# A change to a kernel

A Trainium2 kernel in raw Bass for eight cores. Each change is traced through the code before it is run; then its result is given, and at the end why.

## The inputs

From the reference program:

~~~python
D_MODEL = 1024
BATCH = 8
SEQ = 2048
DEPTH = 2
N_META = 16
D_A = D_MODEL // 2
D_B = D_MODEL // 2
CONV_A_WIDTH = 31
POOL_WINDOWS = (2, 4, 8, 16)
N_POOL = len(POOL_WINDOWS)
POOL_C = D_B // N_POOL
D_IN_AB = 2 * D_A + D_B
D_C = D_MODEL
CONV_C_WIDTH = 3
D_IN_C = 3 * D_C
D_FF = 2816
CONV_F_WIDTH = 3
DEEPNORM_ALPHA = (2.0 * DEPTH) ** 0.25
DEEPNORM_BETA = (8.0 * DEPTH) ** -0.25
LN_EPS = 1e-5
N_EVEN = (DEPTH + 1) // 2
N_ODD = DEPTH // 2
kernel_name = "hybrid_conformer_pool_shortconv_encoder"
def setup_inputs(seed: int = 0) -> dict:
    key = jax.random.key(seed)
    ks = iter(jax.random.split(key, 40))
    nrm = lambda shape, s: jax.random.normal(next(ks), shape, jnp.float32) * s
    d = D_MODEL
    return {
        "x": nrm((BATCH, SEQ, d), 1.0),
        "meta_tokens": nrm((N_META, d), 1.0),
        "w_in_ab": nrm((N_EVEN, d, D_IN_AB), d ** -0.5),
        "b_in_ab": nrm((N_EVEN, D_IN_AB), 0.02),
        "conv_a_w": nrm((N_EVEN, CONV_A_WIDTH, D_A), CONV_A_WIDTH ** -0.5),
        "conv_a_b": nrm((N_EVEN, D_A), 0.02),
        "norm_a_g": 1.0 + nrm((N_EVEN, D_A), 0.05),
        "norm_a_b": nrm((N_EVEN, D_A), 0.02),
        "pool_w": nrm((N_EVEN, N_POOL, POOL_C, POOL_C), POOL_C ** -0.5),
        "pool_scale": 1.0 + nrm((N_EVEN, D_B), 0.1),
        "w_out_ab": nrm((N_EVEN, D_A + D_B, d), (D_A + D_B) ** -0.5 * DEEPNORM_BETA),
        "b_out_ab": nrm((N_EVEN, d), 0.02),
        "w_in_c": nrm((N_ODD, d, D_IN_C), d ** -0.5),
        "b_in_c": nrm((N_ODD, D_IN_C), 0.02),
        "conv_c_w": nrm((N_ODD, CONV_C_WIDTH, D_C), CONV_C_WIDTH ** -0.5),
        "conv_c_b": nrm((N_ODD, D_C), 0.02),
        "w_out_c": nrm((N_ODD, D_C, d), D_C ** -0.5 * DEEPNORM_BETA),
        "b_out_c": nrm((N_ODD, d), 0.02),
        "mix_ln_g": 1.0 + nrm((DEPTH, d), 0.05),
        "mix_ln_b": nrm((DEPTH, d), 0.02),
        "ffn_w_up": nrm((DEPTH, d, 2 * D_FF), d ** -0.5),
        "ffn_b_up": nrm((DEPTH, 2 * D_FF), 0.02),
        "ffn_conv_w": nrm((DEPTH, CONV_F_WIDTH, D_FF), CONV_F_WIDTH ** -0.5),
        "ffn_conv_b": nrm((DEPTH, D_FF), 0.02),
        "ffn_w_down": nrm((DEPTH, D_FF, d), D_FF ** -0.5 * DEEPNORM_BETA),
        "ffn_b_down": nrm((DEPTH, d), 0.02),
        "ffn_ln_g": 1.0 + nrm((DEPTH, d), 0.05),
        "ffn_ln_b": nrm((DEPTH, d), 0.02),
    }
~~~

## The kernel

This version passes the check below. Parts that the changes do not touch are left out, as marked.

~~~python
import sys
import numpy as np
from contextlib import ExitStack
import concourse.bass as bass
import concourse.mybir as mybir
from concourse.bass_utils import run_bass_kernel_spmd
F32 = mybir.dt.float32
BF16 = mybir.dt.bfloat16
AF = mybir.ActivationFunctionType
ALU = mybir.AluOpType
D = 1024
NCH = 8
SEQ = 2048
NMETA = 16
T = SEQ + NMETA
TT = 344
NT = 6
HT = 3 * TT
TW = 348
CUT = {"m0": 1032, "f0": 1031, "m1": 1030, "f1": 1029}
ENDS = {"f0": 1032, "m1": 1031, "f1": 1030}
# ... lines 22 to 25 left out
    B = CUT[stage]
    return [(0, TT), (TT, 2 * TT), (2 * TT, B), (B, HT + TT), (HT + TT, HT + 2 * TT), (HT + 2 * TT, T)]
def in_tiles(stage):
    B = ENDS[stage]
# ... lines 30 to 32 left out
    return [i for i in range(NSEG) if POINTS[i] < b and POINTS[i + 1] > a]
DFF = 2816
NFC = 22
# ... lines 36 to 43 stand in the diff
]
PCOL = {}
_c = 0
# ... lines 47 to 49 left out
NPCOL = _c
DCOL = {"hbg": 0, "hbv": 4, "ag": 8, "cc": 8 + 32, "eps": 8 + 64, "w1b": 8 + 65}
NDCOL = 8 + 65 + 44
GA_M0IN, GA_M0OUT, GA_F0UP, GA_M1IN, GA_M1OUT, GA_F1UP = 0, 6, 10, 32, 44, 48
NGA = 70
def _vec_cols(v):
    v = np.asarray(v, np.float32).reshape(-1, 128)
    return np.ascontiguousarray(v.T)
# ... lines 58 to 69 stand in the diff
        _vec_cols(f("mix_ln_b")), _vec_cols(f("ffn_b_up")), _vec_cols(f("ffn_conv_w")),
        _vec_cols(f("ffn_conv_b")), _vec_cols(f("ffn_b_down")), _vec_cols(f("ffn_ln_g")),
        _vec_cols(f("ffn_ln_b")),
    ], axis=1)
# ... lines 74 to 97 left out
    wA = np.stack(groups, 0)
# ... lines 99 to 105 left out
    wB = np.stack(slabs, 0)
    poolw = np.ascontiguousarray(f("pool_w")[0].transpose(1, 0, 2))
    ctab = np.zeros((128, 256), np.float32)
# ... lines 109 to 111 left out
        base = 128 + g * 32
# ... lines 113 to 123 left out
    meta = f("meta_tokens")
    xts = []
# ... lines 126 to 132 stand in the diff
        self.eng, self.fn, self.reads, self.writes, self.dma = eng, fn, tuple(reads), tuple(writes), dma
        self.deps = []
        self.signal = False
        self.sigval = 0
        self.waits = []
class Sched:
# ... lines 139 to 143 left out
    def op(self, eng, fn, reads=(), writes=(), dma=None):
        touched = set(reads) | set(writes)
        if self.pending and not self.in_deferred:
            last = -1
            for i, it in enumerate(self.pending):
                if it[1] & touched:
                    last = i
            if last >= 0:
                items = self.pending[:last + 1]
                del self.pending[:last + 1]
                self._run(items)
        o = Op(eng, fn, reads, writes, dma)
        o.tag = sys._getframe(1).f_lineno
        self.ops.append(o)
        return o
# ... lines 159 to 169 left out
    def pe_unit(self):
        if self.in_deferred or not self.pending:
            return
        for it in self.pending:
            it[0] -= 1
        due = [i for i, it in enumerate(self.pending) if it[0] <= 0]
        if not due:
            return
        last = max(due)
        items = self.pending[:last + 1]
        del self.pending[:last + 1]
        self._run(items)
    def flush(self):
        items = self.pending[:]
        del self.pending[:]
        self._run(items)
    def analyze(self):
# ... lines 187 to 234 left out
        for o in self.ops:
# ... lines 236 to 240 left out
            wd = waited[o.eng]
            for key, v in need.items():
                if v > wd.get(key, 0):
                    wd[key] = v
                    o.waits.append((key, v))
        return cnt
    def sem_keys(self):
        keys = []
        for o in self.ops:
            k = o.dma if o.dma is not None else (o.eng if o.signal else None)
            if k is not None and k not in keys:
                keys.append(k)
        return keys
    def emit(self, eng, handle, sems):
        for o in self.ops:
            if o.eng != eng:
                continue
            held = o.waits[-1:] if eng in ("act", "dve") and o.fn is not None else []
            for key, v in o.waits[:len(o.waits) - len(held)]:
                handle.wait_ge(sems[key], v)
            inst = o.fn(handle)
            for key, v in held:
                inst.wait_op(sems[key], v, "sem-ge")
            if o.dma is not None:
                inst.then_inc(sems[o.dma], 16)
            elif o.signal:
                inst.then_inc(sems[eng], 1)
# ... lines 268 to 276 left out
def build(n_stages=4, max_ops=None):
    nc = bass.Bass("TRN2", target_bir_lowering=False, dynamic_dma_scratch_size=8192)
    S = Sched()
    es = ExitStack()
    def dram(name, shape, kind):
        return nc.dram_tensor(name, shape, F32, kind=kind).ap()
    xT = dram("xT", [128, NCH, T], "ExternalInput")
    pt_d = dram("pt", [128, NPCOL], "ExternalInput")
    wA = dram("wA", [NGA, 128, 8, 256], "ExternalInput")
# ... lines 286 to 291 stand in the diff
    hb = sb("hb", [128, NCH, T], BF16)
    hr = sb("hr", [128, NCH, T], F32)
    HW = T - min(CUT.values())
    ARENA_E = NFC * HW
    arena = sb("arena", [128, ARENA_E], BF16)
    ringA = sb("ringA", [128, 4, 8, 256], BF16)
    RB_SLOTS = 3
    ringB = sb("ringB", [128, RB_SLOTS, NFC, 128], BF16)
    PT = sb("PT", [128, NPCOL], F32)
    DT = sb("DT", [128, NDCOL], F32)
    CT = sb("CT", [128, 128], F32)
    ident = sb("ident", [128, 128], BF16)
    negI = sb("negI", [128, 4, 128], BF16)
    ones8 = sb("ones8", [128, 128], BF16)
    ones4 = sb("ones4", [128, 128], BF16)
    poolw = sb("poolw_sb", [128, 4, 128], BF16)
    zz = sb("zz", [128, 2, NCH, TW], BF16)
    zb = zz[:, 0]
    zsq = zz[:, 1]
    ZZ_KEYS = [("zb", c) for c in range(NCH)] + [("zsq", c) for c in range(NCH)]
    st = sb("st", [128, 1, 2, TW], F32)
    NTF = 4
    tf = sb("tf", [128, NTF, 352], F32)
    GW = HW + 3
    gb2 = sb("gb2", [128, 2, GW], BF16)
    cb2 = sb("cb2", [128, 2, HW + 1], F32)
    gsave = sb("gsave", [128, NFC], BF16)
    pbuf = sb("pbuf", [128, 2, TT], BF16)
    etmp = sb("etmp", [128, 2, 8], F32)
    ps = [es.enter_context(nc.psum_tensor(f"ps{i}", [128, 512], F32)) for i in range(8)]
# ... lines 322 to 345 stand in the diff
    def dcol(name, idx=0):
        c = DCOL[name] + idx
# ... lines 348 to 350 left out
    def bank():
        b = state["bank"]
        state["bank"] = (b + 1) % NGBANK
        return ps[b], ("ps", b)
    def tfslot():
        i = state["tf"]
        state["tf"] = (i + 1) % NTF
        return tf[:, i, :], ("tf", i)
# ... lines 359 to 361 left out
        return pbuf[:, i, :], ("pb", i)
    ring = {"a_next": 0, "b_next": 0}
# ... lines 364 to 373 stand in the diff
        for h in range(2):
            for i in range(4):
# ... lines 376 to 406 left out
    def b_slab(expect):
# ... lines 408 to 410 left out
        b_prefetch(n + RB_SLOTS - 1)
        s = n % RB_SLOTS
# ... lines 413 to 421 stand in the diff
        return [("hr", c, i) for i in segs(a, b)]
    def mm_hb(pe, bk, wslot, c0, a, b):
        inst = None
        for kc in range(8):
            inst = pe.matmul(bk[:, 0:b - a], wslot[:, kc, c0:c0 + 128], hb[:, kc, a:b],
                             start=(kc == 0), stop=(kc == 7))
        return inst
# ... lines 429 to 497 stand in the diff
                for c in range(nch):
                    inst = pe.matmul(bm[:, 0:n], ones[:, :], zbv[:, zo + c, 0:n], start=(c == 0), stop=(c == nch - 1))
                for c in range(nch):
                    inst = pe.matmul(be[:, 0:n], ones[:, :], zqv[:, zo + c, 0:n], start=(c == 0), stop=(c == nch - 1))
# ... lines 502 to 516 left out
        def piece0():
            p0a()
# ... lines 519 to 528 stand in the diff
            if c == nch - 1 and it.get("after"):
                it["after"]()
# ... lines 531 to 534 left out
        if split:
            piece0.parts = [p0a, p0b, p0c]
# ... lines 537 to 546 stand in the diff
            nch = it["nch"]
            touched = set(ZZ_KEYS) | {k for ks in it["keys"] for k in ks} | set(it["outs"])
            if i + 1 < len(items):
                touched |= {k for ks in items[i + 1]["keys"] for k in ks}
            p0, A, B, C = ln_pieces(it, split=True)
            steps = [[f] for f in p0.parts] if split0 else [[p0]]
            n0 = len(steps)
            for k in range(nch + 2):
                ops = []
                if k < nch:
                    ops.append(A[k])
                if 0 <= k - 1 < nch:
                    ops.append(B[k - 1])
                if 0 <= k - 2 < nch:
                    ops.append(C[k - 2])
                steps.append(ops)
# ... lines 563 to 616 stand in the diff
        if ln_idx in (0, 2):
            gname, bname, li = "mix_ln_g", "mix_ln_b", ln_idx // 2
        else:
            gname, bname, li = "ffn_ln_g", "ffn_ln_b", ln_idx // 2
        src = lambda c: hr[:, c, a:b]
        keys = [hr_keys(c, a, b) for c in range(NCH)]
        def epi(c):
            if span is not None:
                S.op("act", lambda e: e.activation(out=hr[:, c, a:b], in_=hr[:, c, a:b], func=AF.Identity,
                                                   bias=pcol(bname, li * 8 + c), scale=pcol(gname, li * 8 + c)),
                     reads=keys[c] + ["PT"], writes=keys[c])
                if c % 2 and span[1] == T:
                    store(c - 1, c + 1)
            elif final:
                S.op("dve", lambda e: e.tensor_scalar(out=hr[:, c, a:b], in0=hr[:, c, a:b],
                                                        scalar1=pcol(gname, li * 8 + c), scalar2=pcol(bname, li * 8 + c),
                                                        op0=ALU.mult, op1=ALU.add),
                     reads=keys[c] + ["PT"], writes=keys[c])
            else:
                S.op("act", lambda e: e.activation(out=hb[:, c, a:b], in_=hr[:, c, a:b], func=AF.Identity,
                                                     bias=pcol(bname, li * 8 + c), scale=pcol(gname, li * 8 + c)),
                     reads=keys[c] + ["PT"], writes=[("hb", i) for i in segs(a, b)])
                S.op("dve", lambda e: e.tensor_scalar(out=hr[:, c, a:b], in0=hr[:, c, a:b],
                                                        scalar1=dcol("ag", ln_idx * 8 + c), scalar2=dcol("cc", ln_idx * 8 + c),
                                                        op0=ALU.mult, op1=ALU.add),
                     reads=keys[c] + ["DT"], writes=keys[c])
        def store(c0=0, c1=NCH):
            o0 = max(a, NMETA)
            S.op("sp", lambda e: e.dma_start(out=outT[:, c0:c1, o0 - NMETA:b - NMETA], in_=hr[:, c0:c1, o0:b]),
# ... lines 646 to 655 stand in the diff
            for t in tiles:
                a, b = otl[t]
                n = b - a
                for ocl in range(2):
# ... lines 660 to 671 stand in the diff
            if not scale_todo:
# ... lines 673 to 699 stand in the diff
                    S.op("pe", lambda pe, bg_=bg_, a=a, b=b, wslot=wslot: mm_hb(pe, bg_, wslot, 0, a, b),
                         reads=[wk] + hb_keys(a, b), writes=[kg])
# ... lines 702 to 704 left out
                    vh, kvh = tfslot()
                    S.op("act", lambda e, bg_=bg_, th=th, n=n, j=j: e.activation(out=th[:, 0:n], in_=bg_[:, 0:n], func=AF.Tanh,
                                                                                bias=dcol("hbg", j), scale=0.5),
                         reads=[kg, "DT"], writes=[kth])
# ... lines 709 to 720 stand in the diff
                    n = b - a
                    for jl in range(2):
                        j = 2 * i + jl
                        bu, ku = bank()
                        S.op("pe", lambda pe, bu=bu, a=a, b=b, wslot=wslot, jl=jl: mm_hb(pe, bu, wslot, jl * 128, a, b),
                             reads=[wk] + hb_keys(a, b), writes=[ku])
                        S.op("act", lambda e, bu=bu, n=n, j=j, a=a: e.activation(out=ubuf[:, j, col(a):col(a) + n], in_=bu[:, 0:n],
# ... lines 728 to 770 stand in the diff
                    wd = 2 ** (g + 1)
                    bA, kA = bank()
                    def taps(pe, bA=bA, g=g, wd=wd, a=a):
                        inst = None
# ... lines 775 to 785 left out
                    for edge in (0, 1):
# ... lines 787 to 800 left out
                        S.op("dve", lambda e, pb=pb, e0=e0, et=et: e.tensor_tensor(
                            out=pb[:, e0:e0 + 8], in0=pb[:, e0:e0 + 8], in1=et, op=ALU.add),
                            reads=[kp, ke], writes=[kp])
                    def part2(pb=pb, kp=kp, g=g, a=a, t=t):
# ... lines 805 to 839 stand in the diff
             reads=kbuf + kcb + ["PT"], writes=kcb)
        S.op("dve", lambda e: e.scalar_tensor_tensor(out=cb[:, 0:n], in0=buf[:, 2:n + 2], scalar=w2, in1=cb[:, 0:n],
                                                     op0=ALU.mult, op1=ALU.add),
             reads=kbuf + kcb + ["PT"], writes=kcb)
    def stage_ffn(l, h):
# ... lines 845 to 847 left out
        lo, hi = otl[0][0], otl[2][1]
        nh = hi - lo
        tiles = [h * 3 + i for i in range(3)]
        ga0 = GA_F0UP if l == 0 else GA_F1UP
        cw = lambda k, j: pcol("ffn_conv_w", (l * 3 + k) * 22 + j)
        if l == 0 and h == 0:
# ... lines 854 to 860 stand in the diff
            x = j % 2
            gb = gb2[:, x, :]
            cb, kcb = cbs[j % 3]
# ... lines 864 to 866 left out
            for i in range(3):
# ... lines 868 to 871 left out
                S.op("act", lambda e, i=i, a=a, n=n: e.activation(
                    out=gb[:, a - lo + 1:a - lo + 1 + n], in_=ps[i][:, 0:n], func=AF.Identity,
                    bias=pcol("ffn_b_up", l * 44 + j), scale=1.0),
                    reads=[("ps", i), "PT"], writes=[("g2", x, i)])
# ... lines 876 to 882 stand in the diff
            taps(gb, cb, nh, cw(0, j), cw(2, j), [("g2", x, y) for y in range(5)], kcb)
            if h == 0:
# ... lines 885 to 901 left out
                    reads=[("ps", 3 + i), "PT"] + kcb, writes=[("hid", j, tiles[i])])
                S.pe_unit()
        final = (n_stages == 2 * l + 2)
# ... lines 905 to 1023 left out
    def stage_m1(h):
        otl = out_tiles("m1")[3 * h:3 * h + 3]
        itl = in_tiles("m1")[3 * h:3 * h + 3]
        lo, hi = otl[0][0], otl[2][1]
# ... lines 1028 to 1035 left out
        tiles = [h * 3 + i for i in range(3)]
# ... lines 1037 to 1078 left out
        for ii in range(4):
# ... lines 1080 to 1084 left out
            wslot, wk = a_group(GA_M1IN + 8 + ii)
            b_unit(2 * ii, 0, wslot, wk)
            m1_taps(2 * ii + 1)
            b_unit(2 * ii + 1, 1, wslot, wk)
# ... lines 1089 to 1102 stand in the diff
    a_prefetch(0)
    for c in range(NCH):
        S.op("pool", lambda e, c=c: e.dma_start(out=hb[:, c, XS:T], in_=xT[:, c, XS:T], max_dma_last_dim=4096),
             writes=[("hbc", c, 1)], dma=("s_xb2", c))
        if c == 3:
            a_prefetch(1)
    S.op("pool", lambda e: e.dma_start(out=poolw[:, :, :], in_=poolw_d[:, :, :]), writes=["poolw"], dma="s_pw")
    for t in range(NT):
        a, b = t * TT, (t + 1) * TT
# ... lines 1112 to 1117 stand in the diff
    for g in range(4):
        S.op("dve", lambda e, g=g: e.tensor_scalar(out=negI[:, g, :], in0=ident[:, :], scalar1=-float(2 ** (g + 1) - 1),
# ... lines 1120 to 1135 left out
    for l in range(2):
        w1, up, cbi = PCOL["ffn_conv_w"] + (l * 3 + 1) * 22, PCOL["ffn_b_up"] + l * 44, PCOL["ffn_conv_b"] + l * 22
        d0 = DCOL["w1b"] + l * 22
        S.op("dve", lambda e, w1=w1, up=up, d0=d0: e.tensor_tensor(out=DT[:, d0:d0 + 22], in0=PT[:, w1:w1 + 22],
                                                                   in1=PT[:, up:up + 22], op=ALU.mult),
             reads=["PT"], writes=["DT"])
# ... lines 1142 to 1151 stand in the diff
    if n_stages >= 3:
        stage_m1(0)
# ... lines 1154 to 1160 left out
    n_out = sum(1 for o in S.ops if o.dma == "osem")
    if n_out:
        S.op("sp", lambda e: e.wait_ge(SEMS["osem"], 16 * n_out), reads=[], writes=[])
    S.analyze()
    SEMS = {}
    for k in S.sem_keys():
        SEMS[k] = es.enter_context(nc.semaphore("s_" + "_".join(str(x) for x in (k if isinstance(k, tuple) else (k,)))))
# ... lines 1168 to 1187 left out
    n_stages = int(inputs.pop("_n_stages", 4))
    max_ops = inputs.pop("_max_ops", None)
    shared, xts = host_layout(inputs)
    if (n_stages, max_ops) not in _CACHE:
# ... lines 1192 to 1195 left out
    outs = []
# ... lines 1197 to 1200 left out
~~~

## The check

Each version is built for the chip and then run in the instruction-level simulator with its race detector on. The run must end, and the outputs must be finite and agree with the reference within bounds. A version can fail by a data race, a semaphore race, a deadlock, NaN or inf, wrong values, a read of memory that it has not written, or a refusal by the build. The simulator fills memory that was never written with NaN and refuses most reads of bytes that still belong to an earlier tile.

## Change 1, to the kernel above

~~~diff
--- before.py
+++ after.py
@@ -36,8 +36,14 @@
 ALPHA = 4.0 ** 0.25
 EPS = 1e-5
 HALO = 15
+HX = 16
+PH = 4
+NB = 9
+HB_T = HT // PH
+TB_T = TT // PH
+XQ = HB_T + 2 * HX // PH
 PVECS = [
-    ("b_in_ab", 12), ("conv_a_w", 31 * 4), ("conv_a_b", 4), ("norm_a_g", 4), ("norm_a_b", 4),
+    ("b_in_ab", 12), ("conv_a_bq", 16), ("norm_a_g", 4), ("norm_a_b", 4),
     ("pool_scale", 4), ("b_out_ab", 8), ("b_in_c", 24), ("conv_c_w", 3 * 8), ("conv_c_b", 8),
     ("b_out_c", 8), ("mix_ln_g", 16), ("mix_ln_b", 16), ("ffn_b_up", 88), ("ffn_conv_w", 2 * 3 * 22),
     ("ffn_conv_b", 44), ("ffn_b_down", 16), ("ffn_ln_g", 16), ("ffn_ln_b", 16),
@@ -58,12 +64,25 @@
 def _group_cols(W, cols):
     sub = W[:, cols]
     return np.ascontiguousarray(sub.reshape(8, 128, -1).transpose(1, 0, 2))
+def _phase_bias(v):
+    return np.ascontiguousarray(np.tile(v.reshape(16, 32), (1, PH)).T)
+def _tap_table(w):
+    wc = w.reshape(31, 16, 32)
+    tab = np.zeros((PH, 32, 16, NB, PH), np.float32)
+    for qi in range(PH):
+        for qo in range(PH):
+            for be in range(NB):
+                k = PH * be + qi - qo - 1
+                if 0 <= k < 31:
+                    tab[qi, :, :, be, qo] = wc[k].T
+    mask = np.tile(np.eye(32, dtype=np.float32), (PH, 1))
+    return np.concatenate([tab.reshape(128, 16 * NB * PH), mask], axis=1)
 def _rng(a, n=128):
     return list(range(a, a + n))
 def host_layout(inp):
     f = lambda k: np.asarray(inp[k], np.float32)
     pt = np.concatenate([
-        _vec_cols(f("b_in_ab")[0]), _vec_cols(f("conv_a_w")[0]), _vec_cols(f("conv_a_b")[0]),
+        _vec_cols(f("b_in_ab")[0]), _phase_bias(f("conv_a_b")[0]),
         _vec_cols(f("norm_a_g")[0]), _vec_cols(f("norm_a_b")[0]), _vec_cols(f("pool_scale")[0]),
         _vec_cols(f("b_out_ab")[0]), _vec_cols(f("b_in_c")[0]), _vec_cols(f("conv_c_w")[0]),
         _vec_cols(f("conv_c_b")[0]), _vec_cols(f("b_out_c")[0]), _vec_cols(f("mix_ln_g")),
@@ -126,7 +145,8 @@
     for b in range(x.shape[0]):
         h0 = np.concatenate([meta, x[b]], axis=0)
         xts.append(np.ascontiguousarray(h0.T.reshape(8, 128, T).transpose(1, 0, 2)))
-    return dict(pt=pt, wA=wA, wB=wB, poolw=poolw, ctab=ctab), xts
+    ttab = _tap_table(f("conv_a_w")[0])
+    return dict(pt=pt, wA=wA, wB=wB, poolw=poolw, ctab=ctab, ttab=ttab), xts
 class Op:
     __slots__ = ("eng", "fn", "reads", "writes", "dma", "deps", "signal", "sigval", "waits", "tag", "pos")
     def __init__(self, eng, fn, reads, writes, dma):
@@ -286,6 +306,8 @@
     wB = dram("wB", [16, 128, NFC, 128], "ExternalInput")
     poolw_d = dram("poolw", [128, 4, 128], "ExternalInput")
     ctab_d = dram("ctab", [128, 256], "ExternalInput")
+    NTAB = 16 * NB * PH
+    ttab_d = dram("ttab", [128, NTAB + 32], "ExternalInput")
     outT = dram("outT", [128, NCH, SEQ], "ExternalOutput")
     def sb(name, shape, dt):
         return es.enter_context(nc.sbuf_tensor(name, shape, dt))
@@ -322,24 +344,36 @@
     def aview(off, c, w):
         return arena[:, off:off + c * w].rearrange("p (c w) -> p c w", c=c)
     AW = HT + 2 * HALO
-    abuf = aview(0, 4, AW)
-    ubuf = aview(4 * AW, 4, AW)
-    cat = aview(8 * AW, 8, HT)
-    d31b = arena[:, 8 * AW + 8 * HT: 8 * AW + 8 * HT + 31 * 128].rearrange("p (k m) -> p k m", k=31)
-    d31a = arena[:, 8 * AW: 8 * AW + 31 * 128].rearrange("p (k m) -> p k m", k=31)
-    assert 8 * AW + 8 * HT + 31 * 128 <= ARENA_E
+    AQ = 4 * PH * XQ
+    abuf = arena[:, 0:AQ].rearrange("p (c q t) -> p c q t", c=4, q=PH)
+    xq = arena[:, AQ:2 * AQ].rearrange("p (g t) -> p g t", g=16)
+    ubuf = aview(2 * AQ, 4, AW)
+    CAT0 = 2 * AQ + 4 * AW
+    WT0 = CAT0 + 8 * HT
+    wtab = arena[:, WT0:WT0 + 2 * NTAB].bitcast(F32)
+    mask = arena[:, WT0 + 2 * NTAB:WT0 + 2 * NTAB + 32]
+    assert WT0 + 2 * NTAB + 32 <= ARENA_E and 4 * HT <= AQ
+    def cat(h, c, a, n):
+        if h == 0:
+            o = CAT0 + c * HT
+        else:
+            o = c * HT if c < 4 else AQ + (c - 4) * HT
+        return arena[:, o + a:o + a + n]
+    MXE = NB * 128
+    cbflat = cb2.rearrange("p a w -> p (a w)").bitcast(BF16)
+    gbflat = gb2.rearrange("p a w -> p (a w)")
+    mxs = [cbflat[:, i * MXE:(i + 1) * MXE] for i in range(3)] + [gbflat[:, 0:MXE]]
+    MXK = [("mx", i) for i in range(4)]
+    assert 3 * MXE <= 4 * (HW + 1) and MXE <= 2 * GW
     CVW = HW + 3
     cvb = aview(0, 8, CVW)
     ybuf = aview(8 * CVW, 8, HW)
     assert 8 * CVW + 8 * HW <= ARENA_E
     hid = aview(0, NFC, HW)
     ac32 = ringB[:, :, :, :].rearrange("p s k m -> p (s k m)")[:, 0:2 * 4 * HT].bitcast(F32) \
-        .rearrange("p (c w) -> p c w", c=4)
+        .rearrange("p (c q t) -> p c q t", c=4, q=PH)
     assert 2 * 4 * HT <= RB_SLOTS * NFC * 128
     RB_KEYS = [("rB", s) for s in range(RB_SLOTS)]
-    zz2 = arena[:, 0:2 * NCH * TW].rearrange("p (a c w) -> p a c w", a=2, c=NCH)
-    zz3 = arena[:, 8 * AW + 8 * HT: 8 * AW + 8 * HT + 2 * 4 * TT].rearrange("p (a c w) -> p a c w", a=2, c=4)
-    HID_H1_KEYS = [("hid", kc, t) for kc in range(NFC) for t in (3, 4, 5)]
     def pcol(name, idx):
         c = PCOL[name] + idx
         return PT[:, c:c + 1]
@@ -364,10 +398,11 @@
     a_order = []
     b_order = []
     def plan_stage_groups():
-        for h in range(2):
-            a_order.extend(range(GA_M0IN, GA_M0IN + 6))
-        for h in range(2):
-            a_order.extend(range(GA_M0OUT, GA_M0OUT + 4))
+        a_order.extend(range(GA_M0IN, GA_M0IN + 6))
+        a_order.extend(range(GA_M0IN, GA_M0IN + 4))
+        a_order.extend(range(GA_M0OUT, GA_M0OUT + 4))
+        a_order.extend(range(GA_M0IN + 4, GA_M0IN + 6))
+        a_order.extend(range(GA_M0OUT, GA_M0OUT + 4))
         for h in range(2):
             a_order.extend(range(GA_F0UP, GA_F0UP + 22))
             b_order.extend(range(0, 3 if n_stages == 2 and h == 1 else 8))
@@ -413,9 +448,9 @@
         return ringB[:, s], ("rB", s)
     def hb_keys(a, b):
         ks = [("hb", i) for i in segs(a, b)]
-        if a < HT + HALO:
+        if a < HT + HX:
             ks += [("hbc", c, 0) for c in range(NCH)]
-        if b > HT + HALO:
+        if b > HT + HX:
             ks += [("hbc", c, 1) for c in range(NCH)]
         return ks
     def hr_keys(c, a, b):
@@ -429,69 +464,35 @@
     def mm_generic(pe, bk, n, wslot, c0, src, nk, sa):
         inst = None
         for kc in range(nk):
-            inst = pe.matmul(bk[:, 0:n], wslot[:, kc, c0:c0 + 128], src[:, kc, sa:sa + n],
+            inst = pe.matmul(bk[:, 0:n], wslot[:, kc, c0:c0 + 128], src(kc, sa, n),
                              start=(kc == 0), stop=(kc == nk - 1))
         return inst
-    def build_diag(dst, k, colap, keys):
-        S.op("dve", lambda e: e.tensor_scalar(out=dst[:, k, :], in0=ident[:, :], scalar1=colap, scalar2=None, op0=ALU.mult),
-             reads=["ident", "PT"], writes=list(keys))
     def ln_prelude(it):
-        src, keys, nch, n = it["src"], it["keys"], it["nch"], it["n"]
-        zo = 4 if it.get("alt") else 0
-        if it.get("alt") == 3:
-            for c in range(nch):
-                S.op("act", lambda e, c=c: e.activation(out=zz3[:, 1, c, 0:n], in_=src(c), func=AF.Square),
-                     reads=keys[c] + it.get("xr", []), writes=[("zz3q", c), ("d31b",)])
-                S.op("dve", lambda e, c=c: e.tensor_copy(out=zz3[:, 0, c, 0:n], in_=src(c)),
-                     reads=keys[c] + it.get("xr", []), writes=[("zz3b", c), ("d31b",)])
-            return
-        if it.get("alt") == 8:
-            for c in range(nch):
-                S.op("act", lambda e, c=c: e.activation(out=zz2[:, 1, c, 0:n], in_=src(c), func=AF.Square),
-                     reads=keys[c], writes=[("zz2q", c)] + HID_H1_KEYS)
-                S.op("dve", lambda e, c=c: e.tensor_copy(out=zz2[:, 0, c, 0:n], in_=src(c)),
-                     reads=keys[c], writes=[("zz2b", c)] + HID_H1_KEYS)
-            return
         for f in ln_prelude_ops(it):
             f()
+    def ident_view(ap):
+        return ap
+    def phase_view(ap):
+        return ap.rearrange("p (q t) -> p q t", q=PH)
     def ln_prelude_ops(it):
         src, keys, nch, n = it["src"], it["keys"], it["nch"], it["n"]
-        zo = 4 if it.get("alt") else 0
-        assert it.get("alt") != 8
+        v = it.get("view", ident_view)
         def one(c):
-            S.op("act", lambda e: e.activation(out=zsq[:, zo + c, 0:n], in_=src(c), func=AF.Square),
-                 reads=keys[c] + it.get("xr", []), writes=[("zsq", zo + c)])
-            S.op("dve", lambda e: e.tensor_copy(out=zb[:, zo + c, 0:n], in_=src(c)),
-                 reads=keys[c] + it.get("xr", []), writes=[("zb", zo + c)])
+            S.op("act", lambda e: e.activation(out=v(zsq[:, c, 0:n]), in_=src(c), func=AF.Square),
+                 reads=keys[c] + it.get("xr", []), writes=[("zsq", c)])
+            S.op("dve", lambda e: e.tensor_copy(out=v(zb[:, c, 0:n]), in_=src(c)),
+                 reads=keys[c] + it.get("xr", []), writes=[("zb", c)])
         return [(lambda c=c: one(c)) for c in range(nch)]
     def ln_pieces(it, split=False):
         src, keys, nch, n, ones, epilogue = it["src"], it["keys"], it["nch"], it["n"], it["ones"], it["epi"]
         xr = it.get("xr", [])
+        v = it.get("view", ident_view)
         zbv, zqv, zbk, zqk = zb, zsq, "zb", "zsq"
-        if it.get("alt"):
-            if it.get("alt") == 8:
-                zo = 0
-                zbv, zqv, zbk, zqk = zz2[:, 0], zz2[:, 1], "zz2b", "zz2q"
-            else:
-                assert nch <= 4
-                zo = 4
-            mean_sb, st_a = tf[:, 0, 0:n], tf[:, 1, 0:n]
-            km_, ka_ = ("tf", 0), ("tf", 1)
-            bm, km = ps[4], ("ps", 4)
-            be, ke = ps[5], ("ps", 5)
-        else:
-            zo = 0
-            mean_sb, st_a = st[:, 0, 0, 0:n], st[:, 0, 1, 0:n]
-            km_, ka_ = ("st", "m"), ("st", "a")
-            bm, km = ps[6], ("ps", 6)
-            be, ke = ps[7], ("ps", 7)
-        if it.get("alt") == 3:
-            zo = 0
-            zbv, zqv, zbk, zqk = zz3[:, 0], zz3[:, 1], "zz3b", "zz3q"
-            mean_sb, st_a = tf[:, 2, 0:n], tf[:, 3, 0:n]
-            km_, ka_ = ("tf", 2), ("tf", 3)
-            bm, km = ps[2], ("ps", 2)
-            be, ke = ps[3], ("ps", 3)
+        zo = 0
+        mean_sb, st_a = st[:, 0, 0, 0:n], st[:, 0, 1, 0:n]
+        km_, ka_ = ("st", "m"), ("st", "a")
+        bm, km = ps[6], ("ps", 6)
+        be, ke = ps[7], ("ps", 7)
         def p0a():
             def stats(pe):
                 inst = None
@@ -519,10 +520,10 @@
             p0b()
             p0c()
         def stA(c):
-            S.op("dve", lambda e: e.tensor_tensor(out=src(c), in0=src(c), in1=bm[:, 0:n], op=ALU.mult),
+            S.op("dve", lambda e: e.tensor_tensor(out=src(c), in0=src(c), in1=v(bm[:, 0:n]), op=ALU.mult),
                  reads=keys[c] + [km] + xr, writes=keys[c])
         def stB(c):
-            S.op("dve", lambda e: e.tensor_tensor(out=src(c), in0=src(c), in1=be[:, 0:n], op=ALU.add),
+            S.op("dve", lambda e: e.tensor_tensor(out=src(c), in0=src(c), in1=v(be[:, 0:n]), op=ALU.add),
                  reads=keys[c] + [ke] + xr, writes=keys[c])
         def stC(c):
             epilogue(c)
@@ -537,10 +538,7 @@
             return piece0, [(lambda c=c: stA(c)) for c in range(nch)], [(lambda c=c: stB(c)) for c in range(nch)], \
                 [(lambda c=c: stC(c)) for c in range(nch)]
         return [piece0] + [(lambda c=c: chunk(c)) for c in range(nch)]
-    def ln_part2(it):
-        for p in ln_pieces(it):
-            p()
-    def ln_chain(items, base=1, per=13, split0=True, stride=1):
+    def ln_chain(items, base=1, per=13, split0=True, stride=1, merge=1):
         ln_prelude(items[0])
         for i in range(len(items)):
             it = items[i]
@@ -563,54 +561,13 @@
             if i + 1 < len(items):
                 for jn, f in enumerate(ln_prelude_ops(items[i + 1])):
                     steps[n0 + jn // 2].append(f)
+            steps = [[f for g in steps[k:k + merge] for f in g] for k in range(0, len(steps), merge)]
             assert len(steps) <= per
             for k, ops in enumerate(steps):
                 def run(ops=ops):
                     for f in ops:
                         f()
                 S.defer(base + stride * (per * i + k), touched, run)
-    def ln_pair(A, B, C):
-        def skew(sets, n):
-            for k in range(n + 2):
-                for (_, sa, sb_, sc) in sets:
-                    if k < n:
-                        sa[k]()
-                for (_, sa, sb_, sc) in sets:
-                    if 0 <= k - 1 < n:
-                        sb_[k - 1]()
-                for (_, sa, sb_, sc) in sets:
-                    if 0 <= k - 2 < n:
-                        sc[k - 2]()
-        ln_prelude(A)
-        ln_prelude(B)
-        pa = ln_pieces(A, split=True)
-        pb_ = ln_pieces(B, split=True)
-        pa[0]()
-        pb_[0]()
-        ln_prelude(C)
-        skew([pa, pb_], A["nch"])
-        pc = ln_pieces(C, split=True)
-        pc[0]()
-        skew([pc], C["nch"])
-    def ln_triple(A, B, C):
-        its = (A, B, C)
-        for it in its:
-            ln_prelude(it)
-        sets = [ln_pieces(it, split=True) for it in its]
-        for parts in zip(*[p[0].parts for p in sets]):
-            for f in parts:
-                f()
-        n = A["nch"]
-        for k in range(n + 2):
-            for (_, sa, sb_, sc) in sets:
-                if k < n:
-                    sa[k]()
-            for (_, sa, sb_, sc) in sets:
-                if 0 <= k - 1 < n:
-                    sb_[k - 1]()
-            for (_, sa, sb_, sc) in sets:
-                if 0 <= k - 2 < n:
-                    sc[k - 2]()
     STAGES = ("m0", "f0", "m1", "f1")
     def main_ln_item(ln_idx, t, final, span=None):
         a, b = span or out_tiles(STAGES[ln_idx])[t]
@@ -646,10 +603,9 @@
                  reads=[k for ks in keys[c0:c1] for k in ks], dma="osem")
         return dict(src=src, keys=keys, nch=NCH, n=b - a, ones=ones8, epi=epi, outs=[] if final else [("hb", i) for i in segs(a, b)],
                     after=(store if final and (span is None or span[1] != T) else None))
-    def out_proj(h, src, first_group, ln_idx, final, stride=1):
+    def out_proj(h, src, first_group, ln_idx, final, **chain):
         otl = out_tiles(STAGES[ln_idx])
         lo = otl[3 * h][0]
-        xk = [("catmem",), ("catmem2",)] if first_group == GA_M0OUT else []
         tiles = [h * 3 + i for i in range(3)]
         for gi in range(4):
             wslot, wk = a_group(first_group + gi)
@@ -660,12 +616,12 @@
                     oc = gi * 2 + ocl
                     bk, kb = bank()
                     S.op("pe", lambda pe, bk=bk, ocl=ocl, a=a, n=n, wslot=wslot: mm_generic(pe, bk, n, wslot, ocl * 128, src, 8, a - lo),
-                         reads=[wk] + xk + [("msrc", c, t) for c in range(8)], writes=[kb])
+                         reads=[wk] + [("msrc", c, t) for c in range(8)], writes=[kb])
                     S.op("dve", lambda e, bk=bk, oc=oc, a=a, b=b, n=n: e.tensor_tensor(out=hr[:, oc, a:b], in0=bk[:, 0:n],
                                                                                        in1=hr[:, oc, a:b], op=ALU.add),
                          reads=[kb] + hr_keys(oc, a, b), writes=hr_keys(oc, a, b))
                 S.pe_unit()
-        ln_chain([main_ln_item(ln_idx, t, final) for t in tiles], stride=stride)
+        ln_chain([main_ln_item(ln_idx, t, final) for t in tiles], **chain)
     scale_todo = [(t, c) for t in range(NT) for c in range(NCH)]
     def scale_hr(n):
         for _ in range(n):
@@ -673,27 +629,36 @@
                 return
             t, c = scale_todo.pop(0)
             a, b = t * TT, (t + 1) * TT
-            S.op("dve", lambda e, c=c, a=a, b=b: e.tensor_scalar(out=hr[:, c, a:b], in0=hr[:, c, a:b], scalar1=ALPHA,
+            S.op("pool", lambda e, c=c, a=a, b=b: e.tensor_scalar(out=hr[:, c, a:b], in0=hr[:, c, a:b], scalar1=ALPHA,
                                                                   scalar2=pcol("b_out_ab", c), op0=ALU.mult, op1=ALU.add),
                  reads=hr_keys(c, a, b) + ["PT"], writes=hr_keys(c, a, b))
+    mxi = {"i": 0, "built": 0}
+    def build_mx():
+        i = mxi["built"]
+        if i >= 32:
+            return
+        mxi["built"] += 1
+        g, s_ = i % 16, i % 4
+        S.op("dve" if i % 2 else "pool", lambda e: e.tensor_tensor(
+            out=mxs[s_].rearrange("p (k m) -> p k m", m=32),
+            in0=mask[:, :].unsqueeze(1).to_broadcast([128, NB * PH, 32]),
+            in1=wtab[:, g * NB * PH:(g + 1) * NB * PH].unsqueeze(2).to_broadcast([128, NB * PH, 32]), op=ALU.mult),
+            reads=["wtab"], writes=[("mx", s_)])
     def stage_m0(h, ph):
         lo, hi = h * HT, (h + 1) * HT
         elo, ehi = max(0, lo - HALO), min(T, hi + HALO)
         col = lambda tok: tok - lo + HALO
         itiles = tile_ranges(elo, ehi, 3)
         otiles = [(t * TT, (t + 1) * TT, t) for t in range(h * 3, h * 3 + 3)]
-        akeys = lambda j: [("abuf", j, x) for x in (0, 1, 2, "pad")]
+        xlo, xhi = max(0, lo - HX), min(T, hi + HX)
+        atiles = [(xlo, xlo + 352), (xlo + 352, xlo + 700), (xlo + 700, xhi)]
         ukeys = lambda j: [("ubuf", j, x) for x in (0, 1, 2, "pad")]
         def p_in():
-            if h == 0:
-                S.op("pool", lambda e: e.memset(abuf[:, :, 0:HALO], 0.0), writes=[("abuf", j, "pad") for j in range(4)])
-                S.op("pool", lambda e: e.memset(ubuf[:, :, 0:HALO], 0.0), writes=[("ubuf", j, "pad") for j in range(4)])
-            else:
-                S.op("pool", lambda e: e.memset(abuf[:, :, AW - HALO:AW], 0.0), writes=[("abuf", j, "pad") for j in range(4)])
-                S.op("pool", lambda e: e.memset(ubuf[:, :, AW - HALO:AW], 0.0), writes=[("ubuf", j, "pad") for j in range(4)])
+            z = 0 if h == 0 else XQ - HX // PH
+            S.op("pool", lambda e: e.memset(abuf[:, :, :, z:z + HX // PH], 0.0), writes=[("abuf", j, "pad") for j in range(4)])
             for j in range(4):
                 wslot, wk = a_group(GA_M0IN + j)
-                for ti, (a, b) in enumerate(itiles):
+                for ti, (a, b) in enumerate(atiles):
                     n = b - a
                     bg_, kg = bank()
                     bv_, kv = bank()
@@ -709,12 +674,23 @@
                     S.op("act", lambda e, bv_=bv_, vh=vh, n=n, j=j: e.activation(out=vh[:, 0:n], in_=bv_[:, 0:n], func=AF.Identity,
                                                                                 bias=dcol("hbv", j), scale=0.5),
                          reads=[kv, "DT"], writes=[kvh])
-                    S.op("dve", lambda e, th=th, vh=vh, n=n, j=j, a=a: e.scalar_tensor_tensor(
-                        out=abuf[:, j, col(a):col(a) + n], in0=th[:, 0:n], scalar=1.0, in1=vh[:, 0:n], op0=ALU.add, op1=ALU.mult),
+                    t0, t1 = (a - lo + HX) // PH, (b - lo + HX) // PH
+                    S.op("dve", lambda e, th=th, vh=vh, n=n, j=j, t0=t0, t1=t1: e.scalar_tensor_tensor(
+                        out=abuf[:, j, :, t0:t1].rearrange("p q t -> p t q"),
+                        in0=th[:, 0:n].rearrange("p (t q) -> p t q", q=PH), scalar=1.0,
+                        in1=vh[:, 0:n].rearrange("p (t q) -> p t q", q=PH), op0=ALU.add, op1=ALU.mult),
                         reads=[kth, kvh], writes=[("abuf", j, ti)])
                     S.pe_unit()
-                    if h == 1:
-                        scale_hr(3)
+                    scale_hr(2 if h == 1 else 0)
+                for q in range(PH):
+                    for k in range(4):
+                        S.op("sp", lambda e, j=j, q=q, k=k: e.dma_start(out=xq[q * 32:q * 32 + 32, j * 4 + k, :],
+                                                                        in_=abuf[k * 32:k * 32 + 32, j, q, :]),
+                             reads=[("abuf", j, x) for x in (0, 1, 2, "pad")], writes=[("xq", j * 4 + k, q)], dma=("dX", j * 4 + k))
+                build_mx()
+        def p_u():
+            pc = 0 if h == 0 else AW - HALO
+            S.op("pool", lambda e: e.memset(ubuf[:, :, pc:pc + HALO], 0.0), writes=[("ubuf", j, "pad") for j in range(4)])
             for i in range(2):
                 wslot, wk = a_group(GA_M0IN + 4 + i)
                 for ti, (a, b) in enumerate(itiles):
@@ -728,43 +704,39 @@
                                                                                 func=AF.Identity, bias=pcol("b_in_ab", 8 + j), scale=1.0),
                              reads=[ku, "PT"], writes=[("ubuf", j, ti)])
                     S.pe_unit()
-                    if h == 1:
-                        scale_hr(3)
-            build31(1)
-        def dsel(j):
-            return (d31a, [("catmem",)]) if j % 2 == 0 else (d31b, [("d31b",)])
-        def build31(j):
-            dbuf, dkeys = dsel(j)
-            for k in range(31):
-                build_diag(dbuf, k, pcol("conv_a_w", k * 4 + j), dkeys)
+            pend = None
+            for (a, b, t) in otiles:
+                for g in range(4):
+                    p2 = pool_unit(a, b, t, g)
+                    if pend is not None:
+                        pend()
+                    pend = p2
+                    if h == 0:
+                        scale_hr(2)
+            pend()
         def p_conv():
-            order = [1, 0, 3, 2]
-            u = 0
-            pend2 = [None]
-            for idx, j in enumerate(order):
-                dbuf, dkeys = dsel(j)
-                if idx + 1 < 4:
-                    build31(order[idx + 1])
-                for (a, b, t) in otiles:
-                    bc, kc_ = bank()
-                    def conv(pe, bc=bc, a=a, j=j, dbuf=dbuf):
-                        inst = None
-                        for k in range(31):
-                            c0 = a - lo + k
-                            inst = pe.matmul(bc[:, 0:TT], dbuf[:, k, :], abuf[:, j, c0:c0 + TT], start=(k == 0), stop=(k == 30))
-                        return inst
-                    S.op("pe", conv, reads=list(dkeys) + akeys(j), writes=[kc_])
-                    S.op("act", lambda e, bc=bc, j=j, a=a: e.activation(out=ac32[:, j, a - lo:a - lo + TT], in_=bc[:, 0:TT],
-                                                                        func=AF.Identity, bias=pcol("conv_a_b", j), scale=1.0),
-                         reads=[kc_, "PT"], writes=[("ac32", j, t)] + RB_KEYS)
-                    S.pe_unit()
-                    pa, pb_, pt = otiles[u // 4]
-                    p2 = pool_unit(pa, pb_, pt, u % 4)
-                    if pend2[0] is not None:
-                        pend2[0]()
-                    pend2[0] = p2
-                    u += 1
-            pend2[0]()
+            for g in range(16):
+                j, k = g // 4, g % 4
+                s_ = mxi["i"] % 4
+                mxi["i"] += 1
+                bc, kc_ = bank()
+                def conv(pe, bc=bc, g=g, s_=s_):
+                    inst = None
+                    for be in range(NB):
+                        inst = pe.matmul(bc[:, 0:HB_T], mxs[s_][:, be * 128:(be + 1) * 128], xq[:, g, be:be + HB_T],
+                                         start=(be == 0), stop=(be == NB - 1))
+                    return inst
+                S.op("pe", conv, reads=[("mx", s_)] + [("xq", g, q) for q in range(PH)], writes=[kc_])
+                build_mx()
+                sg, ks = tfslot()
+                S.op("act", lambda e, bc=bc, g=g, sg=sg: e.activation(out=sg[:, 0:HB_T], in_=bc[:, 0:HB_T], func=AF.Identity,
+                                                                      bias=pcol("conv_a_bq", g), scale=1.0),
+                     reads=[kc_, "PT"], writes=[ks])
+                for q in range(PH):
+                    S.op("sp", lambda e, j=j, q=q, k=k, sg=sg: e.dma_start(out=ac32[k * 32:k * 32 + 32, j, q, :],
+                                                                           in_=sg[q * 32:q * 32 + 32, 0:HB_T]),
+                         reads=[ks], writes=[("ac32", j, t, k, q) for (_, _, t) in otiles], dma=("dC", g))
+                S.pe_unit()
         def pool_unit(a, b, t, g):
             if True:
                 if True:
@@ -805,35 +777,30 @@
                         bP, kP = bank()
                         S.op("pe", lambda pe: pe.matmul(bP[:, 0:TT], poolw[:, g, :], pb[:, 0:TT], start=True, stop=True),
                              reads=[kp, "poolw"], writes=[kP])
-                        S.op("act", lambda e: e.activation(out=cat[:, 4 + g, a - lo:a - lo + TT], in_=bP[:, 0:TT],
+                        S.op("act", lambda e: e.activation(out=cat(h, 4 + g, a - lo, TT), in_=bP[:, 0:TT],
                                                              func=AF.Identity, bias=0.0, scale=pcol("pool_scale", g)),
-                             reads=[kP, "PT"], writes=[("msrc", 4 + g, t), ("catmem2",)])
+                             reads=[kP, "PT"], writes=[("msrc", 4 + g, t)])
                     S.pe_unit()
                     return part2
         def p_lna():
             items = []
             for (a, b, t) in otiles:
-                src = lambda c, a=a: ac32[:, c, a - lo:a - lo + TT]
-                keys = [[("ac32", c, t)] for c in range(4)]
+                t0 = (a - lo) // PH
+                src = lambda c, t0=t0: ac32[:, c, :, t0:t0 + TB_T]
+                keys = [[("ac32", c, t, k, q) for k in range(4) for q in range(PH)] for c in range(4)]
                 def epi(c, a=a, t=t, src=src, keys=keys):
-                    S.op("act", lambda e: e.activation(out=cat[:, c, a - lo:a - lo + TT], in_=src(c), func=AF.Silu,
-                                                         bias=pcol("norm_a_b", c), scale=pcol("norm_a_g", c)),
-                         reads=keys[c] + ["PT"] + RB_KEYS, writes=[("msrc", c, t), ("catmem",)])
-                lna = dict(src=src, keys=keys, nch=4, n=TT, ones=ones4, epi=epi, outs=[("msrc", c, t) for c in range(4)],
-                           xr=RB_KEYS)
-                items.append(lna)
-            if h == 0:
-                ln_chain(items, base=1, per=7, split0=False)
-            else:
-                A, B, C = items
-                B["alt"] = True
-                C["alt"] = 3
-                ln_triple(A, B, C)
+                    S.op("act", lambda e: e.activation(out=cat(h, c, a - lo, TT).rearrange("p (t q) -> p q t", q=PH), in_=src(c),
+                                                       func=AF.Silu, bias=pcol("norm_a_b", c), scale=pcol("norm_a_g", c)),
+                         reads=keys[c] + ["PT"] + RB_KEYS, writes=[("msrc", c, t)])
+                items.append(dict(src=src, keys=keys, nch=4, n=TT, ones=ones4, epi=epi, outs=[("msrc", c, t) for c in range(4)],
+                                  xr=RB_KEYS, view=phase_view))
+            ln_chain(items, base=1, per=7, split0=False)
         def p_out():
             scale_hr(100)
-            out_proj(h, cat, GA_M0OUT, 0, final=(n_stages == 1), stride=(1 if h == 0 else 4))
+            out_proj(h, lambda kc, sa, n: cat(h, kc, sa, n), GA_M0OUT, 0, final=(n_stages == 1),
+                     **(dict(base=10, per=7, merge=2) if h == 0 else dict(stride=4)))
         for p in ph:
-            {"in": p_in, "conv": p_conv, "lna": p_lna, "out": p_out}[p]()
+            {"in": p_in, "u": p_u, "conv": p_conv, "lna": p_lna, "out": p_out}[p]()
     def taps(buf, cb, n, w0, w2, kbuf, kcb):
         S.op("dve", lambda e: e.scalar_tensor_tensor(out=cb[:, 0:n], in0=buf[:, 0:n], scalar=w0, in1=cb[:, 0:n],
                                                      op0=ALU.mult, op1=ALU.add),
@@ -854,7 +821,7 @@
             b_prefetch(RB_SLOTS - 1)
         for x in range(2):
             pad = 0 if h == 0 else nh + 1
-            S.op("pool", lambda e, x=x, pad=pad: e.memset(gb2[:, x, pad:pad + 1], 0.0), writes=[("g2", x, y) for y in range(5)])
+            S.op("pool", lambda e, x=x, pad=pad: e.memset(gb2[:, x, pad:pad + 1], 0.0), writes=[("g2", x, y) for y in range(5)] + MXK)
         cbs = [(cb2[:, 0, :], [("cb", 0)]), (cb2[:, 1, :], [("cb", 1)]),
                (tf.rearrange("p s w -> p (s w)"), [("tf", i) for i in range(NTF)])]
         def g_part(j, wslot, wk):
@@ -876,7 +843,7 @@
                 S.op("act", lambda e, i=i, oa=oa, no=no: e.activation(
                     out=cb[:, oa - lo:oa - lo + no], in_=ps[i][:, 0:no], func=AF.Identity,
                     bias=dcol("w1b", l * 22 + j), scale=cw(1, j)),
-                    reads=[("ps", i), "PT", "DT"], writes=kcb)
+                    reads=[("ps", i), "PT", "DT"], writes=kcb + (MXK if l == 0 and h == 0 and j < 2 else []))
                 S.pe_unit()
             if j:
                 silu(j - 1)
@@ -1089,14 +1056,14 @@
         if h == 0:
             S.op("pool", lambda e: e.tensor_copy(out=gsave[:, 0:8].rearrange("p (c w) -> p c w", w=1), in_=cvb[:, :, nh:nh + 1]),
                  reads=[("cv", j, 2) for j in range(8)], writes=[("gsave", j) for j in range(8)])
-        out_proj(h, ybuf, GA_M1OUT, 2, final=(n_stages == 3), stride=(1 if h == 0 else 4))
+        out_proj(h, lambda kc, sa, n: ybuf[:, kc, sa:sa + n], GA_M1OUT, 2, final=(n_stages == 3), stride=(1 if h == 0 else 4))
     S.op("sp", lambda e: e.dma_start(out=PT[:, :], in_=pt_d[:, :]), writes=["PT"], dma="s_pt")
     S.op("sp", lambda e: e.dma_start(out=CT[:, :], in_=ctab_d[:, 128:256]), writes=["CT"], dma="s_ct")
     for t in range(NT):
         a, b = t * TT, (t + 1) * TT
         pass
     S.op("pool", lambda e: e.dma_start(out=ident[:, :], in_=ctab_d[:, 0:128]), writes=["ident"], dma="s_id")
-    XS = HT + HALO
+    XS = HT + HX
     for c in range(NCH):
         S.op("pool", lambda e, c=c: e.dma_start(out=hb[:, c, 0:XS], in_=xT[:, c, 0:XS], max_dma_last_dim=4096),
              writes=[("hbc", c, 0)], dma=("s_xb", c))
@@ -1112,6 +1079,10 @@
         S.op("sp", lambda e, a=a, b=b: e.dma_start(out=hr[:, :, a:b], in_=xT[:, :, a:b]),
              reads=[("hbc", NCH - 1, 1)], writes=[k for c in range(NCH) for k in hr_keys(c, a, b)], dma=("s_x", t))
     a_prefetch(3)
+    S.op("sp", lambda e: e.dma_start(out=wtab[:, :], in_=ttab_d[:, 0:NTAB]), writes=["wtab"], dma="s_wt")
+    S.op("pool", lambda e: e.dma_start(out=mask[:, :], in_=ttab_d[:, NTAB:NTAB + 32]), writes=["wtab"], dma="s_mk")
+    for _ in range(4):
+        build_mx()
     S.op("dve", lambda e: e.memset(ones8[:, :], 1.0 / 1024.0), writes=["ones"])
     S.op("dve", lambda e: e.memset(ones4[:, :], 1.0 / 512.0), writes=["ones"])
     S.op("dve", lambda e: e.memset(DT[:, DCOL["eps"]:DCOL["eps"] + 1], EPS), writes=["DT"])
@@ -1142,10 +1113,10 @@
         S.op("dve", lambda e, cbi=cbi, d0=d0: e.tensor_tensor(out=DT[:, d0:d0 + 22], in0=DT[:, d0:d0 + 22],
                                                               in1=PT[:, cbi:cbi + 22], op=ALU.add),
              reads=["PT", "DT"], writes=["DT"])
-    stage_m0(0, ["in", "conv", "lna"])
-    stage_m0(1, ["in"])
+    stage_m0(0, ["in", "u", "conv", "lna"])
+    stage_m0(1, ["in", "conv", "lna"])
     stage_m0(0, ["out"])
-    stage_m0(1, ["conv", "lna", "out"])
+    stage_m0(1, ["u", "out"])
     if n_stages >= 2:
         stage_ffn(0, 0)
         stage_ffn(0, 1)
~~~

### Trace

1. Hunks in order.
- Constants: `HX`=16, `PH`=4, `NB`=9, `HB_T`=258, `TB_T`=86, `XQ`=266. `PVECS` loses the tap table and gains `conv_a_bq`.
- Host: `_phase_bias`, `_tap_table`, new input `ttab`.
- Arena: phase-split `abuf`, new `xq`, moved `ubuf`, function `cat(h, c, a, n)`, `wtab`, `mask`; `mxs` lies over `cb2`/`gb2`; `ac32` in ringB is split by phase.
- `a_order`: m0 order in(0), A part of in(1), out(0), U part of in(1), out(1).
- LN: `alt` sets removed, `view` added, `ln_chain` gains `merge`. `out_proj` drops `catmem` keys. `scale_hr` moves to pool.
- `stage_m0`: `build_mx`, `p_in` with DMAs on `("dX", g)`, `p_u`, `p_conv` with DMAs on `("dC", g)` into `ac32`, `p_lna`.
- FFN: `MXK` added to the pad memset and the first `cb` writes. `XS` = HT+16. Loads of `wtab` and `mask`, four initial `build_mx`. New stage order.

2. Arena space. `AQ` = 4·4·266 = 4256. `AW` = 1062, so `CAT0` = 8512+4248 = 12760 and `WT0` = 12760+8256 = 21016. `NTAB` = 576, so the end is 21016+1152+32 = 22200. `ARENA_E` = 22·1035 = 22770. `4 * HT` = 4128 ≤ 4256. `MXE` = 1152: 3456 ≤ 4144 and 1152 ≤ 2076. These asserts hold, and the F32 view at byte 42032 is a multiple of 4.

3. Tap arithmetic. Output token 4·t+qo reads `xq` column t+be at phase qi, token 4(t+be)+qi−16. Tap k needs an offset of k−15, so k = 4be+qi−qo−1, as in `_tap_table`. The largest column read is 8+258 = 266 = `XQ`. Tile edges for h=0 are 0, 352, 700, 1048; with +16 all divide by 4. For h=1 they start at 1016 with the same widths, 352, 348 and 348, and end at 2064. The formula closes.

4. LN step counts. `p_lna` uses `base=1, per=7, split0=False`: one piece plus nch+2 = 6 steps gives 7, so the assert holds. `out_proj` for h=0 has 3+10 = 13 steps, merged by 2 into 7, within `per=7`. No build assert fires here.

5. Does each mixing matrix sit in its slot when its convolution reads it? `build_mx` uses `g, s_ = i % 16, i % 4`. The setup calls it four times: i=0..3, groups 0..3 in slots 0..3. `p_in` ends each j with `build_mx()`, so during in(0) i=4..7 put groups 4..7 in slots 0..3. No convolution has run. `p_conv` g=0 then takes `s_ = 0` and multiplies `xq[:, 0]` by the matrix of group 4. Its own `build_mx` makes i=8 into slot 0, so g=4 gets group 8. The shift stays at four. After conv(0) `built` is 24; in(1) makes it 28 by overwriting slots 0..3 with groups 8..11, and conv(1) g=0 uses group 8. The same `("mx", s_)` key orders these accesses, so this is a wrong result and not a race.

6. Is `xq` complete before the PE reads it? Four DMAs per g share `("dX", g)`. The convolution lists all four `("xq", g, q)`, hence it needs the fourth one's total, 64 for the first half. The Trainium skill's DMA page warns that an intermediate value of a shared semaphore proves nothing; here only the full total is needed by this reader. The dependency code is left out, so no more is claimed.

7. What orders writes to `ac32` between halves? The old convolution had `writes=[("ac32", j, t)] + RB_KEYS`, and the LN reads `RB_KEYS` through `xr`. The new DMA has `writes=[("ac32", j, t, k, q) for (_, _, t) in otiles]` with no `RB_KEYS`. Half 0 names t=0,1,2 and half 1 names t=3,4,5. Yet `out=ac32[k * 32:k * 32 + 32, j, q, :]` is the same memory in both. No key connects the halves.

8. Could LN(0) be finished before conv(1), leaving order through the act queue? LN(0) defers steps at units 1..21: item 0 at 1..7, item 1 at 8..14, item 2 at 15..21. The next stage is `stage_m0(1, ["in", "conv", "lna"])`. The new `p_in` calls `S.pe_unit()` 4·3 = 12 times, the U groups having moved to `p_u`. So units 13..21 are still pending when conv(1) starts. `S.op` pulls them forward only if keys meet `touched`: ZZ keys, `ac32` with t≤2, `msrc`. The operations of conv(1) name `mx`, `xq`, `ps`, `wtab`, `tf`, `PT` and `ac32` with t≥3. None meets.

9. By hand: conv(1) g=0..3 issue SP DMAs over all of `ac32` c=0, each g covering its own 32 partitions. Item 2 has its stats after g=2 (unit 15) and `stA(0)` after g=3 (unit 16). `stA(0)` is a DVE multiply that reads and writes `ac32[:, 0, :, 172:258]`, inside the range the DMAs write. Its keys lead to the half-0 DMAs and the bank-6 scale only.

10. Does anything order the two by another route? The DMA waits for `ks`, the act write of `sg`, which precedes `stA(0)` in emission and does not wait for it. `stA(0)` does not wait for any half-1 `dC`. The first waiter on `dC` 0 of this half is the reuse of its `tf` slot by the act of g=4, emitted after `stA(0)`. `stB(0)` and the Silu come later still. For c=1, `stA(1)` at unit 17 follows the DMA of g=4 in the same way. Neither side waits for the other: a data race on SBUF between SP DMA writes and DVE accesses.

11. Remaining places. `cat(1, ...)` lies over `abuf` and `xq`; the act writes in LN(1) and u(1) follow act reads of the convolution banks, whose matmuls waited for `dX`, so that order is transitive. The `MXK` additions order the pad memset and the first `cb` writes after the matmuls reading `mxs`. `scale_hr` on pool touches SBUF only, which GpSimd may access.

12. Weighing. Two faults are certain from the printed lines: matrices shifted by four groups (step 5) and unordered `ac32` accesses (steps 7 to 10). The first shows only when outputs are compared. The second is met during simulation by the race detector, in the middle of stage m0. The forecast is a data race, with wrong values behind it.

Verdict before the run: it fails with a data race (chance of passing: 3 in 100).

### Result

The version failed with a data race.

~~~text
RaceCondition: Single-core race (core 0)
WRITE(ringB) without proper synchronization with prior op WRITE(ringB) which is DVE instruction #111, but this WRITE is only synchronized with DVE instructions through #99. The current op is SDMA packets on HWDGE queue of SP (qSPDynamicHW) engines 0,1,2,3,4,5,6,7,8,9,10,11,12,13,14,15 (#201 on engine 0).
Prior Instruction I-12999 : DVE TensorTensor out=[dt.float32@ringB_set+172:[[4224, 128], [258, 4], [1, 86]]] in=[dt.float32@ringB_set+172:[[4224, 128], [258, 4], [1, 86]], dt.float32@ps7_set:[[512, 128], [1, 344]]] op=AluOpType.add  update:S[s_dve]++1
Current Instruction I-16142 :  SP DMACopy out=[dt.float32@ringB_set:[[4224, 32], [1, 258]]] in=[dt.float32@tf_set:[[1408, 32], [1, 258]]] queue=qSPDynamicHW mode=Copy oob_is_err=True cce_op=AluOpType.bypass single_packet=False ant_dge_precooked=False  update:S[s_dC_0]+=16
~~~

## Trying a fix

Steps 7 to 10 found it: `s_dC_0` writes `ringB` unordered with DVE #111, item 2's `stB(0)`, covering only #99. Shared half-independent keys must pull LN(0) ahead; `RB_KEYS` alone cannot. Step 5's shift and the U halo overwritten by `out(0)` are mended too.

~~~diff
--- before.py
+++ after.py
@@ -401,6 +401,6 @@
         a_order.extend(range(GA_M0IN, GA_M0IN + 6))
         a_order.extend(range(GA_M0IN, GA_M0IN + 4))
+        a_order.extend(range(GA_M0IN + 4, GA_M0IN + 6))
         a_order.extend(range(GA_M0OUT, GA_M0OUT + 4))
-        a_order.extend(range(GA_M0IN + 4, GA_M0IN + 6))
         a_order.extend(range(GA_M0OUT, GA_M0OUT + 4))
         for h in range(2):
@@ -636,5 +636,5 @@
     def build_mx():
         i = mxi["built"]
-        if i >= 32:
+        if i >= min(32, mxi["i"] + 4):
             return
         mxi["built"] += 1
@@ -705,4 +705,5 @@
                              reads=[ku, "PT"], writes=[("ubuf", j, ti)])
                     S.pe_unit()
+        def p_pool():
             pend = None
             for (a, b, t) in otiles:
@@ -736,5 +737,5 @@
                     S.op("sp", lambda e, j=j, q=q, k=k, sg=sg: e.dma_start(out=ac32[k * 32:k * 32 + 32, j, q, :],
                                                                            in_=sg[q * 32:q * 32 + 32, 0:HB_T]),
-                         reads=[ks], writes=[("ac32", j, t, k, q) for (_, _, t) in otiles], dma=("dC", g))
+                         reads=[ks], writes=[("ac32", j, t % 3, k, q) for (_, _, t) in otiles], dma=("dC", g))
                 S.pe_unit()
         def pool_unit(a, b, t, g):
@@ -788,5 +789,5 @@
                 t0 = (a - lo) // PH
                 src = lambda c, t0=t0: ac32[:, c, :, t0:t0 + TB_T]
-                keys = [[("ac32", c, t, k, q) for k in range(4) for q in range(PH)] for c in range(4)]
+                keys = [[("ac32", c, t % 3, k, q) for k in range(4) for q in range(PH)] for c in range(4)]
                 def epi(c, a=a, t=t, src=src, keys=keys):
                     S.op("act", lambda e: e.activation(out=cat(h, c, a - lo, TT).rearrange("p (t q) -> p q t", q=PH), in_=src(c),
@@ -801,5 +802,5 @@
                      **(dict(base=10, per=7, merge=2) if h == 0 else dict(stride=4)))
         for p in ph:
-            {"in": p_in, "u": p_u, "conv": p_conv, "lna": p_lna, "out": p_out}[p]()
+            {"in": p_in, "u": p_u, "pool": p_pool, "conv": p_conv, "lna": p_lna, "out": p_out}[p]()
     def taps(buf, cb, n, w0, w2, kbuf, kcb):
         S.op("dve", lambda e: e.scalar_tensor_tensor(out=cb[:, 0:n], in0=buf[:, 0:n], scalar=w0, in1=cb[:, 0:n],
@@ -1114,8 +1115,8 @@
                                                               in1=PT[:, cbi:cbi + 22], op=ALU.add),
              reads=["PT", "DT"], writes=["DT"])
-    stage_m0(0, ["in", "u", "conv", "lna"])
-    stage_m0(1, ["in", "conv", "lna"])
+    stage_m0(0, ["in", "u", "pool", "conv", "lna"])
+    stage_m0(1, ["in", "conv", "lna", "u"])
     stage_m0(0, ["out"])
-    stage_m0(1, ["u", "out"])
+    stage_m0(1, ["pool", "out"])
     if n_stages >= 2:
         stage_ffn(0, 0)
~~~

With `t % 3`, the first half-1 `dC` DMA meets LN(0)'s `touched`, emits its pending steps and waits for them. The guard keeps builds at most four ahead and still reaches 32. U(1) now reads tokens 1017 to 1031 before `out(0)` rewrites them, and `a_order` follows. The main risk is an ordering hidden in left-out scheduler lines or a later overlap of arena regions; a pass is more likely than not. Chance of passing: 77 in 100.

The patched version passed the check.

The run confirms that the patched program passes the check; it was not run on a chip. The key change cures the race. By its keys, the first half-1 `dC` DMA waits only for the pulled steps that touch chunk 0 of `ac32`; the DMAs of the other chunks wait for theirs. The guard and the reorder mend two wrong-value faults that the code shows, though no run tested any of these hunks alone. Given up: the nine LayerNorm steps still pending, item 1's last two and item 2's seven, no longer spread over conv(1), and U(1)'s six input units no longer follow `out(0)`.

## Why change 1 failed

The scheduler connects operations by key names, so one buffer reused by both halves needs a name common to both or another chain of waits. If half-0 steps are still deferred at the half-1 write, one of that operation's keys must also be in their `touched` set, or they are recorded after the half-1 write. Before the change `RB_KEYS`, written by the convolution's evacuation and read by the LayerNorm, tied them together. The Trainium skill's architecture page calls unsynchronised access to the same memory a real hazard: a chip could lose half-0 values.

By the code, a mixing slot must not be rebuilt before its convolution is recorded. Likewise `hb` tokens 1017 to 1031 must be read for U(1) before the LayerNorm of `out(0)` rewrites them: reads recorded later are ordered after that write.

The trace in hindsight. The forecast of a data race was right. Steps 7 to 10 decided it: no shared key, only 12 units in the new `p_in`, and item 2 still pending when conv(1) starts. Steps 8 and 9 rest partly on the left-out deferral code, and step 6 left the dependency code open. Step 9 worked with `stA(0)`, the neighbour of the reported `stB(0)` on the same bytes.

Two details are off. Step 3 calls 266 the largest column read, but that is the exclusive end of the slice. The last column read is 265, and the bound still holds. The "only" in step 9 leaves out item 2's own `Square`, which reads the same keys on act; it is recorded at unit 9, before conv(1), so it gives no order against a half-1 DMA.

Step 5's second fault recounts correctly: 4+4 builds put group 4 in slot 0 before g=0, and 24+4=28 puts group 8 there in half 1. Its wrong values were never shown by a run. In the patched version the guard in `build_mx` makes the calls in `p_in` build nothing, so conv(0) starts with group 0 in slot 0 and conv(1) does too, after 4+16=20 builds.

Steps 11 and 12 missed a third fault. With `["u", "out"]` after `out(0)`, U(1)'s first tile starts at 1032−15 = 1017, and its `hb` key meets the `outs` of the tile 688 to 1032. `S.op` therefore ran that LayerNorm first, and `base=10` did not hold it back.

To carry over. When a buffer is reused by both halves and a shared slot key is dropped, check that the remaining keys name bytes and not token tiles, or that a chain of waits orders the halves, and count the deferred steps of the first half still pending when the second half writes. When stages are reordered, check also that no halo is read after the other half has rewritten it.
